# Prefetching the residual sums into the output accumulators during the tail of the hidden-expert phase

A Trainium2 kernel in raw Bass, reviewed for correctness before it was run.

## The reference

~~~python
import math
import jax, jax.numpy as jnp
from jax import lax
import numpy as np
D_MODEL = 2048
BATCH = 1
SEQ = 512
DEPTH = 1
DEC_BATCH = 8
DEC_SEQ = 8
PAST_LEN = 4096
PAGE_SIZE = 128
H_RET = 4
DK_RET = 128
DV_RET = 256
H_GLA = 4
DK_GLA = 128
DV_GLA = 256
GLA_RANK = 16
GLA_TEMP = 16.0
D_MIX = H_RET * DV_RET + H_GLA * DV_GLA
CHUNK = 64
ROPE_BASE = 10000.0
PEER_HEADS = 8
PEER_NKEYS = 128
PEER_DQ = 256
PEER_TOPK = 16
PEER_BLOCK = 128
N_EXPERTS = PEER_NKEYS * PEER_NKEYS
EPS = 1e-6
IN_SPLITS = (H_RET * DK_RET, H_RET * DK_RET, H_RET * DV_RET, H_RET * DV_RET,
             H_GLA * DK_GLA, H_GLA * DK_GLA, H_GLA * DV_GLA, H_GLA * DV_GLA, GLA_RANK)
D_IN = sum(IN_SPLITS)
IN_CUTS = tuple(int(c) for c in np.cumsum(IN_SPLITS)[:-1])
kernel_name = "hymba_retnet_gla_peer_step"
def rmsnorm(x, w):
    xf = x.astype(jnp.float32)
    y = xf * lax.rsqrt(jnp.mean(xf * xf, axis=-1, keepdims=True) + EPS)
    return (y * w.astype(jnp.float32)).astype(x.dtype)
def group_norm_heads(o, w, b):
    mu = jnp.mean(o, axis=-1, keepdims=True)
    var = jnp.mean(jnp.square(o - mu), axis=-1, keepdims=True)
    return (o - mu) * lax.rsqrt(var + EPS) * w.astype(jnp.float32) + b.astype(jnp.float32)
def rms_norm_heads(o, w):
    return o * lax.rsqrt(jnp.mean(o * o, axis=-1, keepdims=True) + EPS) * w.astype(jnp.float32)
def rotary(x, pos):
    d = x.shape[-1]
    freqs = ROPE_BASE ** (-jnp.arange(0, d, 2, dtype=jnp.float32) / d)
    ang = pos[:, None] * freqs[None, :]
    cos = jnp.cos(ang)[None, :, None, :]
    sin = jnp.sin(ang)[None, :, None, :]
    x1, x2 = x[..., : d // 2], x[..., d // 2:]
    return jnp.concatenate([x1 * cos - x2 * sin, x1 * sin + x2 * cos], axis=-1)
def to_chunks(t, c):
    b, l, h, d = t.shape
    return t.reshape(b, l // c, c, h, d).transpose(1, 0, 3, 2, 4)
def from_chunks(t):
    n, b, h, c, d = t.shape
    return t.transpose(1, 0, 3, 2, 4).reshape(b, n * c, h, d)
def retention_chunkwise(q, k, v, s0):
    L = q.shape[1]
    c = math.gcd(L, CHUNK)
    log_g = jnp.log1p(-jnp.exp2(-5.0 - jnp.arange(H_RET, dtype=jnp.float32)))
    idx = jnp.arange(c, dtype=jnp.float32)
    dist = idx[:, None] - idx[None, :]
    causal = dist >= 0
    decay_mask = jnp.where(causal[None], jnp.exp(jnp.maximum(dist, 0.0)[None] * log_g[:, None, None]), 0.0)
    q_decay = jnp.exp((idx + 1.0)[None, :] * log_g[:, None])
    k_decay = jnp.exp((c - 1.0 - idx)[None, :] * log_g[:, None])
    chunk_decay = jnp.exp(c * log_g)
    def step(S, inp):
        qc, kc, vc = inp
        scores = jnp.einsum('bhid,bhjd->bhij', qc, kc) * decay_mask[None]
        inner = jnp.einsum('bhij,bhjv->bhiv', scores, vc)
        cross = jnp.einsum('bhid,bhdv->bhiv', qc, S) * q_decay[None, :, :, None]
        S_new = S * chunk_decay[None, :, None, None] + jnp.einsum(
            'bhjd,bhjv->bhdv', kc * k_decay[None, :, :, None], vc)
        return S_new, inner + cross
    S_fin, o = lax.scan(step, s0, (to_chunks(q, c), to_chunks(k, c), to_chunks(v, c)))
    return from_chunks(o), S_fin
def gla_chunked(q, k, v, log_a, s0):
    L = q.shape[1]
    c = math.gcd(L, CHUNK)
    causal = jnp.tril(jnp.ones((c, c), dtype=bool))
    def step(S, inp):
        qc, kc, vc, lac = inp
        bcum = jnp.cumsum(lac, axis=2)
        diff = bcum[:, :, :, None, :] - bcum[:, :, None, :, :]
        m = causal[None, None, :, :, None]
        decay = jnp.where(m, jnp.exp(jnp.where(m, diff, 0.0)), 0.0)
        A = jnp.sum(qc[:, :, :, None, :] * kc[:, :, None, :, :] * decay, axis=-1)
        inner = jnp.einsum('bhij,bhjv->bhiv', A, vc)
        cross = jnp.einsum('bhid,bhdv->bhiv', qc * jnp.exp(bcum), S)
        b_last = bcum[:, :, -1:, :]
        S_new = S * jnp.exp(b_last[:, :, 0, :])[..., None] + jnp.einsum(
            'bhjd,bhjv->bhdv', kc * jnp.exp(b_last - bcum), vc)
        return S_new, inner + cross
    S_fin, o = lax.scan(step, s0, (to_chunks(q, c), to_chunks(k, c), to_chunks(v, c), to_chunks(log_a, c)))
    return from_chunks(o), S_fin
def mixer_block(x, pos, s_ret0, s_gla0, w_norm_mix, w_in, w_gla_a2, b_gla_a,
                gn_ret_w, gn_ret_b, gn_gla_w, w_out):
    B, L, _ = x.shape
    h = rmsnorm(x, w_norm_mix)
    proj = jnp.einsum('bld,de->ble', h, w_in).astype(jnp.float32)
    q_r, k_r, v_r, g_r, q_g, k_g, v_g, g_g, a_lr = jnp.split(proj, IN_CUTS, axis=-1)
    q_r = rotary(q_r.reshape(B, L, H_RET, DK_RET), pos)
    k_r = rotary(k_r.reshape(B, L, H_RET, DK_RET), pos) * (DK_RET ** -0.5)
    o_r, s_ret = retention_chunkwise(q_r, k_r, v_r.reshape(B, L, H_RET, DV_RET), s_ret0.astype(jnp.float32))
    o_r = group_norm_heads(o_r, gn_ret_w, gn_ret_b).reshape(B, L, H_RET * DV_RET) * jax.nn.silu(g_r)
    log_a = jax.nn.log_sigmoid(jnp.einsum('blr,re->ble', a_lr, w_gla_a2.astype(jnp.float32))
                               + b_gla_a.astype(jnp.float32)) / GLA_TEMP
    q_g = q_g.reshape(B, L, H_GLA, DK_GLA) * (DK_GLA ** -0.5)
    o_g, s_gla = gla_chunked(q_g, k_g.reshape(B, L, H_GLA, DK_GLA), v_g.reshape(B, L, H_GLA, DV_GLA),
                             log_a.reshape(B, L, H_GLA, DK_GLA), s_gla0.astype(jnp.float32))
    o_g = rms_norm_heads(o_g, gn_gla_w).reshape(B, L, H_GLA * DV_GLA) * jax.nn.silu(g_g)
    mix = jnp.concatenate([o_r, o_g], axis=-1).astype(x.dtype)
    return x + jnp.einsum('ble,ed->bld', mix, w_out), s_ret, s_gla
def peer_block(x, w_norm_ffn, w_pq, sub_keys1, sub_keys2, u_tab, v_tab):
    B, L, D = x.shape
    h = rmsnorm(x, w_norm_ffn).reshape(B * L, D)
    T = B * L
    Tp = -(-T // PEER_BLOCK) * PEER_BLOCK
    hb = jnp.pad(h, ((0, Tp - T), (0, 0))).reshape(Tp // PEER_BLOCK, PEER_BLOCK, D)
    def one_block(xb):
        q = jnp.einsum('td,de->te', xb, w_pq).astype(jnp.float32).reshape(
            PEER_BLOCK, PEER_HEADS, 2, PEER_DQ // 2)
        s1 = jnp.einsum('thd,hnd->thn', q[:, :, 0], sub_keys1.astype(jnp.float32))
        s2 = jnp.einsum('thd,hnd->thn', q[:, :, 1], sub_keys2.astype(jnp.float32))
        v1, i1 = lax.top_k(s1, PEER_TOPK)
        v2, i2 = lax.top_k(s2, PEER_TOPK)
        cand_s = (v1[..., :, None] + v2[..., None, :]).reshape(PEER_BLOCK, PEER_HEADS, PEER_TOPK * PEER_TOPK)
        cand_i = (i1[..., :, None] * PEER_NKEYS + i2[..., None, :]).reshape(PEER_BLOCK, PEER_HEADS, PEER_TOPK * PEER_TOPK)
        top_s, sel = lax.top_k(cand_s, PEER_TOPK)
        eidx = jnp.take_along_axis(cand_i, sel, axis=-1)
        gate = jax.nn.softmax(top_s, axis=-1)
        u = u_tab[eidx]
        act = jax.nn.gelu(jnp.einsum('thkd,td->thk', u, xb).astype(jnp.float32), approximate=False)
        return jnp.einsum('thk,thkd->td', (gate * act).astype(xb.dtype), v_tab[eidx])
    out = lax.map(one_block, hb).reshape(Tp, D)[:T].reshape(B, L, D)
    return x + out.astype(x.dtype)
def setup_inputs(seed: int = 0) -> dict:
    key = jax.random.key(seed)
    ks = jax.random.split(key, 20)
    n = jax.random.normal
    f32 = jnp.float32
    return {
        "x_prompt": n(ks[0], (BATCH, SEQ, D_MODEL), f32),
        "x_sample": n(ks[1], (DEC_BATCH, DEC_SEQ, D_MODEL), f32),
        "state_ret": 0.5 * n(ks[2], (DEPTH, DEC_BATCH, H_RET, DK_RET, DV_RET), f32),
        "state_gla": 0.5 * n(ks[3], (DEPTH, DEC_BATCH, H_GLA, DK_GLA, DV_GLA), f32),
        "w_norm_mix": 1.0 + 0.01 * n(ks[4], (DEPTH, D_MODEL), f32),
        "w_in": n(ks[5], (DEPTH, D_MODEL, D_IN), f32) * D_MODEL ** -0.5,
        "w_gla_a2": n(ks[6], (DEPTH, GLA_RANK, H_GLA * DK_GLA), f32) * GLA_RANK ** -0.5,
        "b_gla_a": 0.1 * n(ks[7], (DEPTH, H_GLA * DK_GLA), f32),
        "gn_ret_w": 1.0 + 0.01 * n(ks[8], (DEPTH, H_RET, DV_RET), f32),
        "gn_ret_b": 0.01 * n(ks[9], (DEPTH, H_RET, DV_RET), f32),
        "gn_gla_w": 1.0 + 0.01 * n(ks[10], (DEPTH, H_GLA, DV_GLA), f32),
        "w_out": n(ks[11], (DEPTH, D_MIX, D_MODEL), f32) * D_MIX ** -0.5,
        "w_norm_ffn": 1.0 + 0.01 * n(ks[12], (DEPTH, D_MODEL), f32),
        "w_pq": n(ks[13], (DEPTH, D_MODEL, PEER_HEADS * PEER_DQ), f32) * D_MODEL ** -0.5,
        "sub_keys1": n(ks[14], (DEPTH, PEER_HEADS, PEER_NKEYS, PEER_DQ // 2), f32) * (PEER_DQ // 2) ** -0.5,
        "sub_keys2": n(ks[15], (DEPTH, PEER_HEADS, PEER_NKEYS, PEER_DQ // 2), f32) * (PEER_DQ // 2) ** -0.5,
        "u_tab": n(ks[16], (DEPTH, N_EXPERTS, D_MODEL), f32) * D_MODEL ** -0.5,
        "v_tab": 0.5 * n(ks[17], (DEPTH, N_EXPERTS, D_MODEL), f32),
        "w_norm_final": 1.0 + 0.01 * n(ks[18], (D_MODEL,), f32),
    }
def reference(x_prompt, x_sample, state_ret, state_gla, w_norm_mix, w_in, w_gla_a2, b_gla_a,
              gn_ret_w, gn_ret_b, gn_gla_w, w_out, w_norm_ffn, w_pq, sub_keys1, sub_keys2,
              u_tab, v_tab, w_norm_final):
    Bp, Lp, _ = x_prompt.shape
    Bs, Ls, _ = x_sample.shape
    pos_p = jnp.arange(Lp, dtype=jnp.float32)
    pos_s = PAST_LEN + jnp.arange(Ls, dtype=jnp.float32)
    hp, hs = x_prompt, x_sample
    rp_list, gp_list, rs_list, gs_list = [], [], [], []
    for l in range(DEPTH):
        mix_w = (w_norm_mix[l], w_in[l], w_gla_a2[l], b_gla_a[l], gn_ret_w[l], gn_ret_b[l], gn_gla_w[l], w_out[l])
        zero_r = jnp.zeros((Bp, H_RET, DK_RET, DV_RET), jnp.float32)
        zero_g = jnp.zeros((Bp, H_GLA, DK_GLA, DV_GLA), jnp.float32)
        hp, rp, gp = mixer_block(hp, pos_p, zero_r, zero_g, *mix_w)
        hs, rs, gs = mixer_block(hs, pos_s, state_ret[l], state_gla[l], *mix_w)
        ffn_w = (w_norm_ffn[l], w_pq[l], sub_keys1[l], sub_keys2[l], u_tab[l], v_tab[l])
        hp = peer_block(hp, *ffn_w)
        hs = peer_block(hs, *ffn_w)
        rp_list.append(rp)
        gp_list.append(gp)
        rs_list.append(rs)
        gs_list.append(gs)
    y_prompt = rmsnorm(hp, w_norm_final)
    y_sample = rmsnorm(hs, w_norm_final)
    return (y_prompt, y_sample, jnp.stack(rp_list), jnp.stack(gp_list), jnp.stack(rs_list), jnp.stack(gs_list))
_drawn_inputs = setup_inputs
def setup_inputs(seed=0):
    import zlib
    import numpy as np
    out = dict(_drawn_inputs(seed))
    spreads = {}
    factors = {'gn_ret_w': 131.441,
     'gn_ret_b': 123.162,
     'gn_gla_w': 130.406,
     'w_norm_final': 182.834,
     'w_norm_ffn': 34.981}
    for name, (base, spread) in spreads.items():
        noise = np.random.default_rng([zlib.crc32(name.encode()), seed]).standard_normal(out[name].shape)
        drawn = base * np.exp(spread * noise) if base else spread * noise
        out[name] = __import__('jax').numpy.asarray(drawn.astype(out[name].dtype))
    for name, factor in factors.items():
        out[name] = (out[name] * factor).astype(out[name].dtype)
    return out
~~~

## The kernel before

This version passed the check below.

Parts that the change does not touch are left out, as marked.

~~~python
import math
from contextlib import ExitStack
import numpy as np
import concourse.bass as bass
from concourse import mybir
F32 = mybir.dt.float32
F32R = mybir.dt.float32r
U32 = mybir.dt.uint32
ALU = mybir.AluOpType
ACT = mybir.ActivationFunctionType
AX = mybir.AxisListType
P = 128
D = 2048
KT = D // P
SEQ, NSEQ, LSEQ = 512, 8, 8
NSMP = NSEQ * LSEQ
TILES = SEQ // P + 1
PTILES = TILES - 1
TP = TILES * P
PAST = 4096
EPS = 1e-6
H, DK, DV = 4, 128, 256
RANK, TEMP = 16, 16.0
PROJ = 2 * (2 * H * DK + 2 * H * DV)
NB = 512
KQ = 4
QR, KR, VR, GR, QG, KG, VG, GG = 0, 512, 1024, 2048, 3072, 3584, 4096, 5120
SUB, BLK = 8, 32
LOG_A_MIN = -20.0
EXP_MAX = 80.0
HEADS, NKEYS, TOPK, DQ = 8, 128, 16, 128
HK = HEADS * TOPK
DENSE0 = P
ND = PTILES * P - P
GT = 32
NG = ND // GT
CH = 8
NCH = NKEYS // CH
DT = KT // CH
DS = D // (DT * P)
NGATHER = HK + HK // 2
PLAIN = 3
ROWS = 4
U_ROWS = 3
U_RAW = 3
WIDE = 4
NARROW = TOPK // (WIDE + 1) + 1
AHEAD = 3
KEY_ROWS = 2 * HEADS - 4
GAMMA = [1.0 - 2.0 ** (-5 - h) for h in range(H)]
LINE = 128
# ... lines 52 to 70 left out
class Alloc:
# ... lines 72 to 84 left out
    def sb(self, name, shape, dt=F32):
        return self.ctx.enter_context(self.nc.sbuf_tensor(f"{self.name}_{name}", shape, dt))
    def ps(self, name, shape):
        return self.ctx.enter_context(self.nc.psum_tensor(f"{self.name}_{name}", shape, F32))
    def sem(self, name):
        self.sems.append(self.life.enter_context(self.nc.semaphore(f"{self.name}_{name}")))
        return self.sems[-1]
    def gpsimd_dma_sem(self, name):
        return self.nc.alloc_semaphore(f"{self.name}_{name}")
# ... lines 94 to 121 left out
def project(nc, name, ident, ident_dram, src, w_dram, dst, w_col_dram=None, late=False, squares=None, row=None, small=None,
# ... lines 123 to 125 left out
    with ExitStack() as ctx:
# ... lines 127 to 140 left out
        X = held.x if held is not None else [a.sb(f"x{s}", [P, D]) for s in range(2)]
# ... lines 142 to 217 left out
        def _(sp):
            def load_x(t):
# ... lines 220 to 224 left out
                R = tile_rows(t)
# ... lines 226 to 240 left out
            if small is not None:
                sp.wait_ge(turned, 4 * PTILES)
                sp.wait_ge(squared, PTILES)
                sp.dma_start(sraw, small[0].rearrange("p k n -> p (k n)")).then_inc(small_in, 16)
            if keys is None:
# ... lines 246 to 248 left out
            else:
                for blk in range(1, blocks):
                    for q in range(KQ):
                        load(blk, q)
                    if blk == 1:
                        sp.wait_ge(turned, 4 * TILES)
                        sp.wait_ge(row_stored, 48)
                        sp.dma_start(kt, keys).then_inc(keys_in, 16)
            if own is not None:
                for q in range(2):
# ... lines 259 to 271 left out
            if keys is not None:
                for t in range(TILES):
                    sp.wait_ge(key_found, nth_key(blocks - 1, t) + 1)
                    sp.dma_start(best[t], chosen_keys[t][:]).then_inc(best_stored, 16)
                sp.wait_ge(best_stored, 16 * TILES)
        if row is None and before is not None:
# ... lines 278 to 282 left out
        if row is not None:
            @block.gpsimd
            def _(pool):
# ... lines 286 to 288 left out
                for x in range(2):
                    pool.dma_start(row[1, x * NSMP:(x + 1) * NSMP, :], X[PTILES % 2][0:NSMP, :]).then_inc(row_stored, 16)
                pool.wait_ge(row_stored, 48)
                pool.wait_ge(rows_hi, 4 * TILES)
                before.retire()
        @block.scalar
        def _(act):
# ... lines 296 to 323 left out
            def load_residual(blk, t):
                R = tile_rows(t)
                act.dma_start(resid[t][0:R, :], residual[t * P:t * P + R, bass.ds(blk * NB, NB)]).then_inc(resid_in[t], 16)
            def evacuate(blk, t):
                block_of_t = stage_of(blk, t)
                if t == PTILES:
                    act.wait_ge(bank_done, TILES * blk + t + 1)
                    wait(act, staged, TILES * blk)
                    nc.scalar.copy(low_half[:], acc[t][NSMP:P, :]).then_inc(low_copied, 1)
                elif residual is None:
                    act.wait_ge(bank_done, TILES * blk + t + 1)
# ... lines 335 to 338 left out
                    if late:
                        if isinstance(blk, int) and blk == 0:
                            act.wait_ge(normed, t + 1)
                        nc.scalar.activation(stage[t][:], acc[t][:], ACT.Copy, scale=rstd[:, t:t + 1]).then_inc(staged, 1)
                    else:
                        nc.scalar.copy(stage[t][:], acc[t][:]).then_inc(staged, 1)
                if kept_off_dram(blk):
                    return
# ... lines 347 to 368 left out
            if ident_dram is not None:
                act.dma_start(ident[:], ident_dram).then_inc(ident_in, 16)
            if w_col_dram is not None and not scaled:
                act.dma_start(w_col[:], w_col_dram).then_inc(w_col_in, 16)
# ... lines 373 to 412 left out
            if small is not None:
# ... lines 414 to 420 left out
                act.wait_ge(small_done, 1)
                nc.scalar.copy(sstage[:, 0:SEQ], half[0][0:RANK, :]).then_inc(small_copied, 1)
                nc.scalar.copy(slow, half[1][0:RANK, NSMP:P]).then_inc(small_copied, 1)
                act.wait_ge(small_copied, 2)
# ... lines 425 to 439 left out
            if residual is None:
                for t in range(TILES):
                    act.wait_ge(stored[t], 16 * (blocks if keys is None else 1))
            if small is not None:
                act.wait_ge(small_stored, 16)
        @block.vector
        def _(vec):
# ... lines 447 to 506 left out
            def add_residual(blk, t):
                R = tile_rows(t)
# ... lines 509 to 513 left out
                if t < PTILES:
                    nc.vector.tensor_tensor(stage_of(blk, t), acc[t][:], resid[t][:], ALU.add).then_inc(staged, 1)
                    return
                vec.wait_ge(low_copied, blk + 1)
                nc.vector.tensor_tensor(low_half[:], low_half[:], resid[t][0:R, :], ALU.add).then_inc(rstep, 1)
                vec.wait_ge(rstep, blk + 1)
                nc.vector.tensor_tensor(stage[t][0:R, :], acc[t][0:R, :], low_half[:], ALU.add).then_inc(staged, 1)
            def best_of_keys(blk, tiles):
                if keys is None:
# ... lines 523 to 534 left out
            if not first:
                nc.vector.memset(stage[PTILES][NSMP:P, :], 0.0).then_inc(zeroed, 1)
                split_lo(0, 0)
            if w_col_dram is not None:
# ... lines 539 to 545 left out
            if first:
                nc.vector.memset(stage[PTILES][NSMP:P, :], 0.0).then_inc(zeroed, 1)
            if scaled:
                norm_some(2, TILES)
# ... lines 550 to 572 left out
            if small is not None:
                nc.vector.memset(ones, 1.0).then_inc(diag_set, 1)
                for t in range(TILES):
                    R = tile_rows(t)
# ... lines 577 to 584 left out
                vec.wait_ge(small_copied, 2)
                nc.vector.tensor_tensor(sstage[:, SEQ:SEQ + NSMP], half[1][0:RANK, 0:NSMP], slow, ALU.add).then_inc(small_summed, 1)
                nc.vector.tensor_tensor(sstage[:, 0:SEQ], sstage[:, 0:SEQ], turn[2][0:RANK].rearrange("p a b -> p (a b)"),
                                        ALU.mult).then_inc(small_scaled, 1)
# ... lines 589 to 605 left out
        def _(pe):
# ... lines 607 to 666 left out
            def small_products():
                pe.wait_ge(diag_set, TILES + 1)
                for t in range(TILES):
                    R = tile_rows(t)
# ... lines 671 to 714 left out
def project_and_mix(nc, name, c, ident, own, held, w_dram, out_dram, proj, alr_dram, w_a2, gn, states, new_states, normed, mix, before):
# ... lines 716 to 719 left out
    SMP = PTILES
    INST = 4 * TILES
    R_AT, R_LEN, G_AT, G_LEN = 4, 7, 76, 9
    COLS = 2 * DV
    QK, V = (0, 2048), (1024, 3072)
    with ExitStack() as ctx:
# ... lines 726 to 738 left out
        S = a.sb("S", [P, 2, DV])
# ... lines 740 to 768 left out
        T = a.ps("T", [P, 4, P])
        st = T[:].rearrange("p a b -> p (a b)").rearrange("p (h d) -> p h d", h=2)
        X = a.ps("X", [P, 4 * P])
        sc, zo = X[:, 0:2 * P], X[0:NSMP, 2 * P:4 * P]
        O = a.ps("O", [P, 2, DV])
# ... lines 774 to 830 left out
        def seg(t, kind):
            R = rows(t)
# ... lines 833 to 848 left out
        SLOTS = TILES * units
# ... lines 850 to 869 left out
        def _(sp):
# ... lines 871 to 876 left out
            def load_qk(m):
# ... lines 878 to 885 left out
                R = rows(t)
# ... lines 887 to 901 left out
            def load_v_s(g):
# ... lines 903 to 907 left out
                v_landed(g)
                sp.dma_start(v_s[:].rearrange("p h d -> p (h d)"), proj[SEQ:SEQ + NSMP, at_:at_ + COLS]).then_inc(vs_in, 16)
            def load_norm(g):
                wait(sp, mixed, PTILES * g)
                wait(sp, s_mixed, g)
                at_ = (g % 2) * COLS
# ... lines 914 to 994 left out
        def _(pool):
# ... lines 996 to 1010 left out
            def store_samples(g):
                pool.wait_ge(s_mixed, g + 1)
                pool.dma_start(normed[SEQ:SEQ + NSMP, g * COLS:(g + 1) * COLS], out_s[:]).then_inc(s_stored, 16)
            move_in(0)
            move_in(1)
# ... lines 1016 to 1026 left out
            for s in range(2):
                pool.wait_ge(s8_out[s], 16 * H)
                pool.wait_ge(out_stored[s], 16 * PTILES * 2)
            pool.wait_ge(s_stored, 64)
        @block.scalar
        def _(act):
# ... lines 1033 to 1037 left out
            def evict(blk, t):
                e = TILES * blk + t
                act.wait_ge(bank_done, e + 1)
                if t == SMP:
                    wait(act, staged, TILES * blk)
                    nc.scalar.copy(low_half[:], acc[t][NSMP:P, :]).then_inc(low_copied, 1)
                    return
                stage_free(act, e)
                if blk < gated0:
                    nc.scalar.activation(stage[e % 3][:], acc[t][:], ACT.Copy, scale=rstd[:, t:t + 1]).then_inc(staged, 1)
                else:
                    nc.scalar.activation(stage[e % 3][:], acc[t][:], ACT.Silu, scale=rstd[:, t:t + 1]).then_inc(silued, 1)
            def gate_samples(blk):
                e = TILES * blk + SMP
# ... lines 1052 to 1054 left out
            def copy_qk(m):
                R = rows(tile_of(m))
# ... lines 1057 to 1080 left out
            def copy_kl(m):
                R = rows(tile_of(m))
# ... lines 1083 to 1089 left out
            def squares(m):
# ... lines 1091 to 1096 left out
                if m == INST // 2 + 1:
                    act.wait_ge(mixed, PTILES * 2)
                for h in range(2):
                    x = out_s[:, DV * h:DV * (h + 1)] if smp else O[:, h, :]
                    R = rows(tile_of(m))
# ... lines 1102 to 1106 left out
            def roots(m):
                R = rows(tile_of(m))
# ... lines 1109 to 1164 left out
        def _(vec):
# ... lines 1166 to 1171 left out
            def add_halves(blk):
# ... lines 1173 to 1175 left out
                stage_free(vec, e)
                tt(x, acc[SMP][0:NSMP, :], low_half[:], ALU.add).then_inc(halved, 1)
                if blk < gated0:
                    vec.wait_ge(halved, blk + 1)
# ... lines 1180 to 1254 left out
            def log_decay(m):
                t, j = tile_of(m), m - INST // 2
                W = 2 * rows(t)
# ... lines 1258 to 1267 left out
            def decay_args(m):
# ... lines 1269 to 1273 left out
                else:
                    vec.wait_ge(t_made, t_at["kl", m - 1] + 1)
                    vec.wait_ge(x_made, x_at["scores", m - 1] + 1)
                    wait(vec, o_made, nth(m) if not smp else PTILES * pair(m))
                c3 = h3(cu)
                ref8 = cu.rearrange("p (s i) -> p s i", i=SUB)[:, :, SUB // 2 - 1]
                D = seg(t, "D").rearrange("p (b s j) -> p b s j", s=4, j=BLK)
# ... lines 1281 to 1299 left out
            def weigh(m):
# ... lines 1301 to 1305 left out
                D = seg(t, "D").rearrange("p (b s j) -> p b s j", s=4, j=BLK)
# ... lines 1307 to 1377 left out
            def var_r(m):
                R = rows(tile_of(m))
# ... lines 1380 to 1510 left out
        def _(pe):
# ... lines 1512 to 1544 left out
            def scores_r(m):
                R = rows(tile_of(m))
# ... lines 1547 to 1551 left out
            def make_z(m):
                t, h0 = tile_of(m), first_head(m)
                R = rows(t)
# ... lines 1555 to 1561 left out
            def scores_g(m):
# ... lines 1563 to 1566 left out
                D = seg(t, "D").rearrange("p (h g s j) -> p h g s j", h=2, s=4, j=BLK)
# ... lines 1568 to 1671 left out
def constants():
    f = np.float32
    pos = np.concatenate([np.arange(SEQ), np.tile(PAST + np.arange(LSEQ), NSEQ), np.zeros(TP - SEQ - NSMP)]).astype(f)
# ... lines 1675 to 1742 left out
def turns(eng, body, count):
    body(0)
    with eng.Fori(1, count - 1) as i:
        body(i)
    body(count - 1)
class Weights:
    def __init__(self, nc, a, un):
        self.nc, self.un = nc, un
        self.big, self.w_in = [a.sb(f"big{n}", [P, NKEYS * GT]) for n in range(2)], a.sem("w_in")
        self.W = self.big[0][:, 0:CH * ND].rearrange("p (e t) -> p e t", t=ND)
        self.G = self.big[1][:, 0:CH * ND].rearrange("p (g e t) -> p g e t", e=CH, t=GT)
        self.hid = [a.sb(f"hid{s}", [P, ND]) for s in range(2)]
        self.hid_stored = [a.sem(f"hid_stored{s}") for s in range(2)]
        self.weighed, self.gated, self.hi_done, self.lo_done = (
            a.sem(x) for x in ("weighed", "gated", "w_hi_done", "w_lo_done"))
        self.rows = a.sb("first_rows", [P, U_ROWS * D])
        at = nc.sbuf_base - U_ROWS * D * 4
        self.hi, self.lo = ([nc.alloc_sbuf_tensor_at(f"w_{name}0", [P, CH, ND], F32R, offset=at + n * CH * ND * 4)]
                            for n, name in enumerate(("hi", "lo")))
    def widen(self, a):
        self.hi.append(a.sb("w_hi1", [P, CH, ND], F32R))
        self.lo.append(a.sb("w_lo1", [P, CH, ND], F32R))
    def half(self, h):
        return slice(CH // 2 * h, CH // 2 * (h + 1))
    def weigh(self, vec, c, e):
        if e == 0:
            vec.wait_ge(self.w_in, 32 * (c + 1))
        w = self.W[:, e].rearrange("p (g t) -> p g t", t=GT)
        self.nc.vector.tensor_tensor(w, w, self.G[:, :, e], ALU.mult).then_inc(
            self.gated if e % (CH // 2) == CH // 2 - 1 else self.weighed, 1)
    def split_hi(self, act, c, s, h):
        act.wait_ge(self.gated, 2 * c + h + 1)
        if c > 0:
            wait(act, self.un.done, self.un.all_done(DS * (c - 1)))
        e = self.half(h)
        self.nc.scalar.copy(self.hi[s][:, e, :], self.W[:, e]).then_inc(self.hi_done, 1)
    def split_lo(self, vec, c, s, h):
        vec.wait_ge(self.hi_done, 2 * c + h + 1)
        if c > 0:
            wait(vec, self.un.done, self.un.all_done(DS * (c - 1)))
        e = self.half(h)
        self.nc.vector.tensor_tensor(self.lo[s][:, e, :], self.W[:, e], self.hi[s][:, e, :].bitcast(F32),
                                     ALU.subtract).then_inc(self.lo_done, 1)
def load_chunk(sp, big, w_in, hidden, G, c):
    at = bass.ds(c, 1)
    sp.dma_start(big[0][:, 0:CH * ND], hidden[at].rearrange("c p a t -> (c p) (a t)")).then_inc(w_in, 16)
    sp.dma_start(big[1][:, 0:CH * ND], G[at].rearrange("c p g a t -> (c p) (g a t)")).then_inc(w_in, 16)
def experts_hidden(nc, name, c, ident, un, wt, u_units, v_units, h_hi, h_lo, hidden, queries, keys, best, u_rows, h_rows, h_weight, expert_ids, dots, gates0, G, before):
    HS = 2 * HEADS
    CW = WIDE * TOPK
    C2 = CW + (TOPK - WIDE) * NARROW
    B, groups = 4, ND // 4
    starts, steps = [1, 6, 11, 22, 33], [1, 1, 2, 2, 2]
    first_gather, first_gate, after_gates = 12, 45, NKEYS - 7
    order = [0, PTILES] + list(range(1, PTILES))
    def gathers(n):
        spread = [(0, 0), (first_gather, 0), (first_gate, 42), (NKEYS - 3, NGATHER)]
        for (n0, g0), (n1, g1) in zip(spread, spread[1:]):
            if n0 <= n < n1:
                return range(g0 + (g1 - g0) * (n - n0) // (n1 - n0), g0 + (g1 - g0) * (n + 1 - n0) // (n1 - n0))
        return range(0)
    def step_at(n):
        for t in range(TILES):
# ... lines 1806 to 1813 left out
    with ExitStack() as ctx:
# ... lines 1815 to 1857 left out
        def _(sp):
# ... lines 1859 to 1863 left out
            def load_q(t):
                wait(sp, turned, t)
                R, at = tile_rows(order[t]), P * order[t]
                sp.dma_start(q[0:R, :], queries[at:at + R, D - NB:D]).then_inc(q_in, 16)
            def load_best(t):
                wait(sp, candidates_made, t)
                sp.dma_start(found_keys[:, :, 0:KEY_ROWS, :], best[order[t]]).then_inc(best_in, 16)
            load_q(0)
            sp.dma_start(kt, keys[:, KEY_ROWS:HS, :]).then_inc(keys_in, 16)
            load_best(0)
            un.load(sp, 2, 0, u_units, 2)
            sp.dma_start(iota[:], c["iota"]).then_inc(const_in, 16)
            for n in range(2):
                sp.dma_start(h_row[n][:], h_rows[n]).then_inc(const_in, 16)
            sp.dma_start(row[0], h_weight.partition_broadcast(P)).then_inc(weight_in, 16)
            for n in range(NKEYS):
                s = n % 2
                if n + U_RAW < NKEYS:
                    un.load(sp, n + U_RAW, 0, u_units, n + U_RAW)
                elif n + 2 >= NKEYS:
                    un.load(sp, n + 2, s, v_units, n + 2 - NKEYS)
                if n == NKEYS - 4:
                    for x in range(2):
                        sp.wait_ge(g_stored[x], 16 * NG // 2)
                        sp.wait_ge(hid_stored[x], 16 * CH // 2)
                    load_chunk(sp, big, wt.w_in, hidden, G, 0)
                t, j = step_at(n)
                if n == 0:
                    load_q(1)
                if j == 1 and t + 2 < TILES:
                    load_q(t + 2)
                if j == 1 and t + 1 < TILES:
                    load_best(t + 1)
                for k in gate_groups(n - 2):
                    if (k + 1) * B % GT == 0:
                        store_group((k + 1) * B // GT - 1)
                sp.wait_ge(gelus, n + 1)
                sp.dma_start(hidden[n // CH, :, n % CH, :], act_out[s][:]).then_inc(hid_stored[s], 16)
        @block.gpsimd
        def _(pool):
            before.retire()
            pool.wait_ge(const_in, 48)
            pool.wait_ge(ids_set, 1)
            pool.wait_ge(h_weighed, 2)
            def gather(g):
                wait(pool, row_used, g - U_ROWS + 1)
                pool.sem_inc(carried, 1)
                pool.indirect_dma_start(row[g % U_ROWS], None, u_rows,
                                        bass.IndirectOffsetOnAxis(expert_ids[:, g:g + 1], 0)).then_inc(row_in[g % U_ROWS], 16)
            for n in range(NKEYS):
                for g in gathers(n):
# ... lines 1915 to 1969 left out
        def _(act):
# ... lines 1971 to 2003 left out
            for n in range(NKEYS):
# ... lines 2005 to 2007 left out
                if n == NKEYS - 2:
                    act.wait_ge(row_used, NGATHER)
                    nc.scalar.activation(dots[:], dots[:], ACT.Gelu).then_inc(dot_gelu, 1)
                if n == NKEYS - 1:
                    for h in range(2):
# ... lines 2013 to 2036 left out
        def _(vec):
# ... lines 2038 to 2132 left out
            def dot(g):
                vec.wait_ge(row_in[g % U_ROWS], 16 * (g // U_ROWS + 1))
                r = row[g % U_ROWS]
                v.tensor_tensor_reduce(r, r, h_row[g % 3 // 2][:], 1.0, 0.0, mult, ALU.add,
                                       dots[:, g:g + 1]).then_inc(row_used, 1)
            def firsts_hots(k):
                wait(vec, made, k - 1)
# ... lines 2140 to 2143 left out
            for n in range(NKEYS):
# ... lines 2145 to 2161 left out
                if n == NKEYS - 2:
                    for e in range(CH):
                        wt.weigh(vec, 0, e)
                    vec.wait_ge(dot_gelu, 1)
                    v.tensor_tensor(dots[:], dots[:], gates0[:], mult).then_inc(weighted, 1)
                if n == NKEYS - 1:
                    for h in range(2):
# ... lines 2169 to 2171 left out
class Gathers:
    def __init__(self, nc, a, table, expert_ids, per):
        self.nc, self.table, self.ids, self.per = nc, table, expert_ids, per
        self.row = [a.sb(f"row{s}", [P, D]) for s in range(ROWS)]
        self.id = [a.sb(f"id{j}", [P, 1], U32) for j in range(per)]
        self.row_in = [a.gpsimd_dma_sem(f"row_in{s}") for s in range(ROWS)]
        self.ids_set, self.row_used, self.carried = a.sem("ids_set"), a.sem("row_used"), a.sem("gather_carried")
    def set_id(self, pool, i, j):
        self.nc.gpsimd.tensor_copy(self.id[j][:], self.ids[:, bass.ds(self.per * i + j, 1)]).then_inc(self.ids_set, 1)
    def gather(self, pool, i, j):
        pool.wait_ge(self.ids_set, self.per * i + j + 1)
        wait(pool, self.row_used, self.per * i + j - ROWS + 1)
        pool.sem_inc(self.carried, 1)
        pool.indirect_dma_start(self.row[j % ROWS][:], None, self.table,
                                bass.IndirectOffsetOnAxis(self.id[j][:], 0)).then_inc(self.row_in[j % ROWS], 16)
    def wait_row(self, vec, i, j):
        vec.wait_ge(self.row_in[j % ROWS], 16 * (self.per // ROWS) * i + 16 * (j // ROWS + 1))
        return self.row[j % ROWS]
def outputs(nc, name, un, wt, v_units, hidden, G, v_rows, expert_ids, dots, acc, accg, sums, w_row, y, before, shared):
    mult = ALU.mult
    HC = CH // 2
    DTILES = PTILES - 1
    with ExitStack() as ctx:
        a = Alloc(nc, ctx, name, last=True)
        un.turn_to(NKEYS, DTILES)
        gat = Gathers(nc, a, v_rows, expert_ids, NGATHER // (NCH // 2))
        big, w_in = wt.big, wt.w_in
        junk, half, norm_w = big[0][:, 0:D], big[1][0:NSMP, 0:D], gat.row[0]
        wt.widen(a)
        W_hi, W_lo, w_lo_done = wt.hi, wt.lo, wt.lo_done
        w_op = a.sb("w_op", [P, gat.per])
        mean, root, rstd, tmp, ss = (a.sb(n, [P, TILES]) for n in ("mean", "root", "rstd", "tmp", "ss"))
        part = a.sb("part", [P, DTILES])
        vp = [a.ps(f"vp{b}", [P, NB]) for b in range(2 * DTILES)]
        hi = [x.rearrange("p k n -> p (k n)").rearrange("p (e d) -> p e d", d=NB) for x in un.hi]
        lo = [x.rearrange("p k n -> p (k n)").rearrange("p (e d) -> p e d", d=NB) for x in un.lo]
        added, w_set, cleared = (a.sem(x) for x in ("added", "w_set", "cleared"))
        sums_in, first_in, sample_in, table_in = (a.sem(x) for x in ("sums_in", "first_in", "sample_in", "table_in"))
        norm_in, squared, parts_done, moved, summed, meaned, rooted, done, stored, dstep = (
            a.sem(x) for x in ("norm_in", "squared", "parts_done", "moved", "summed", "meaned", "rooted", "done", "stored", "dstep"))
        block = ctx.enter_context(nc.Block())
        T = NCH // 2
        QB = D // NB
        def unit(i, s, j):
            return DS * (2 * i + s) + j
        def is_last(i, s):
            return 2 * i + s == NCH - 1
        def rows_of(i, s, j):
            if is_last(i, s):
                counts = (2, 2, 1, 2, 2, 2, 1, 0)
                at = gat.per // 2 + sum(counts[:j])
                return range(at, at + counts[j])
            return range(3 * (DS * s + j) // 2, 3 * (DS * s + j + 1) // 2)
        @block.sync
        def _(sp):
            for n in range(2, DS * NCH):
                un.load(sp, NKEYS + n, n % 2, v_units, n)
            sp.wait_ge(gat.row_used, NGATHER - 2)
            sp.dma_start(norm_w[:], w_row.partition_broadcast(P)).then_inc(norm_in, 16)
            sp.wait_ge(done, 1)
            sp.dma_start(y[0:P, :], accg[0][:]).then_inc(stored, 16)
            for t in range(DTILES):
                sp.wait_ge(done, 2 + t)
                sp.dma_start(y[(t + 1) * P:(t + 2) * P, :], acc[t][:]).then_inc(stored, 16)
            sp.wait_ge(done, 2 + DTILES)
            sp.dma_start(y[SEQ:SEQ + NSMP, :], accg[1][0:NSMP, :]).then_inc(stored, 16)
            sp.wait_ge(stored, 16 * TILES)
        @block.gpsimd
# ... lines 2240 to 2256 left out
        def _(act):
            def load_w(c, x):
                act.wait_ge(w_lo_done, 2 * c)
                if c == 1:
                    for s in range(2):
                        act.wait_ge(wt.hid_stored[s], 16 * NKEYS // 2)
                src = (hidden[c].rearrange("p a t -> p (a t)"), G[c].rearrange("p g a t -> p (g a t)"))[x]
                act.dma_start(big[x][:, 0:CH * ND], src).then_inc(w_in, 16)
            def body(i):
                for s in range(2):
                    for j in range(DS):
                        if not (is_last(i, s) and j == DS - 1):
                            un.split_hi(act, NKEYS + unit(i, s, j) + 1, (j + 1) % 2)
                        if j < 2 and not is_last(i, s):
                            load_w(2 * i + s + 1, j)
                        if j in (5, 7) and not is_last(i, s):
                            wt.split_hi(act, 2 * i + s + 1, 1 - s, (j - 5) // 2)
            def square(x, to):
                R, cols = x.shape[0], x.shape[1]
                return nc.scalar.activation(junk[0:R, 0:cols], x, ACT.Square, accum_out=to)
            def roots(n, rows, at):
                act.wait_ge(meaned, n)
                nc.scalar.activation(root[0:rows, at], mean[0:rows, at], ACT.Sqrt).then_inc(rooted, 1)
            act.dma_start(accg[0][:], sums[0:P, :]).then_inc(first_in, 16)
            act.dma_start(accg[1][0:NSMP, :], sums[SEQ:SEQ + NSMP, :]).then_inc(sample_in, 16)
            for t in range(DTILES):
                act.dma_start(acc[t][:], sums[(t + 1) * P:(t + 2) * P, :]).then_inc(sums_in, 16)
            for i in range(T):
                body(i)
            act.wait_ge(w_lo_done, 2 * NCH)
            act.wait_ge(cleared, 2)
            act.wait_ge(added, DTILES * (QB * NCH - 1))
            for t in range(DTILES):
                square(acc[t][:, 0:D - NB], part[:, t:t + 1]).then_inc(parts_done, 1)
                act.wait_ge(parts_done, t + 1)
            nc.scalar.activation(root[:, 2:TILES], part[:], ACT.Sqrt).then_inc(table_in, 1)
            act.wait_ge(gat.row_used, NGATHER)
            nc.scalar.copy(half, accg[1][NSMP:P, :]).then_inc(moved, 1)
            square(accg[0][:], ss[:, 0:1]).then_inc(squared, 1)
            act.wait_ge(squared, 1)
            act.wait_ge(summed, 1)
            square(accg[1][0:NSMP, :], ss[0:NSMP, 1:2]).then_inc(squared, 1)
            act.wait_ge(squared, 2)
            act.wait_ge(table_in, 1)
            roots(1, P, slice(0, 2))
            for t in range(DTILES):
                act.wait_ge(added, DTILES * (QB * NCH - 1) + t + 1)
                square(acc[t][:, D - NB:D], ss[:, 2 + t:3 + t]).then_inc(squared, 1)
                act.wait_ge(squared, 3 + t)
            roots(2, P, slice(2, TILES))
        @block.vector
        def _(vec):
            v, d = nc.vector, Steps(vec, dstep)
            def add(c, q, first=False):
                for t in range(DTILES):
                    k = DTILES * (QB * c + q) + t
                    vec.wait_ge(un.done, NKEYS + DTILES * (DS * c + 2 * q + 1) + t + 1)
                    if first:
                        vec.wait_ge(sums_in, 16 * DTILES)
                    else:
                        wait(vec, added, k + 1 - DTILES * QB)
                    o = acc[t][:, NB * q:NB * (q + 1)]
                    v.tensor_tensor(o, o, vp[DTILES * (q % 2) + t][:], ALU.add).then_inc(added, 1)
            def gathered(i, j):
                r = gat.wait_row(vec, i, j)
                wait(vec, gat.row_used, gat.per * i + j)
                o = accg[j % 3 // 2]
                if i == j == 0:
                    vec.wait_ge(first_in, 16)
                if i == 0 and j == 2:
                    vec.wait_ge(sample_in, 16)
                    vec.wait_ge(cleared, 2)
                v.scalar_tensor_tensor(o[:], r[:], w_op[:, j:j + 1], o[:], mult, ALU.add).then_inc(gat.row_used, 1)
            def mean_square(at):
                v.tensor_scalar(mean[:, at], ss[:, at], 1.0 / D, EPS, mult, ALU.add).then_inc(meaned, 1)
# ... lines 2332 to 2335 left out
            def scale(x, n):
                R = x.shape[0]
                v.scalar_tensor_tensor(x, x, rstd[0:R, n:n + 1], norm_w[0:R, :], mult, mult).then_inc(done, 1)
            def body(i):
                wait(vec, gat.row_used, gat.per * i)
                v.tensor_scalar(w_op[:], dots[:, bass.ds(gat.per * i, gat.per)], 1.0, None, mult).then_inc(w_set, 1)
                vec.wait_ge(w_set, i + 1)
                for s in range(2):
                    c = 2 * i + s
                    for j in range(DS):
# ... lines 2346 to 2356 left out
                        for x in rows_of(i, s, j):
                            gathered(i, x)
            v.memset(accg[1][NSMP:P, :], 0.0).then_inc(cleared, 1)
            v.memset(ss[:], 0.0).then_inc(cleared, 1)
            for i in range(T):
                body(i)
            vec.wait_ge(moved, 1)
            v.tensor_tensor(accg[1][0:NSMP, :], accg[1][0:NSMP, :], half, ALU.add).then_inc(summed, 1)
            vec.wait_ge(squared, 2)
            mean_square(slice(0, 2))
            add(NCH - 1, QB - 1)
            rsqrt(1, slice(0, 2))
            vec.wait_ge(squared, TILES)
            vec.wait_ge(parts_done, DTILES)
            d(v.tensor_tensor(ss[:, 2:TILES], ss[:, 2:TILES], part[:], ALU.add))
            d.wait()
# ... lines 2373 to 2380 left out
        def _(pe):
            mm = nc.tensor.matmul
            for c in range(NCH):
                s = c % 2
                for j in range(DS):
# ... lines 2386 to 2389 left out
                    for t in range(DTILES):
                        if h == 0:
                            wait(pe, added, DTILES * (QB * c + q - 2) + t + 1)
                        o, at = vp[DTILES * (q % 2) + t], slice(t * P, (t + 1) * P)
                        for k in range(HC):
# ... lines 2395 to 2404 left out
def build(nc, x, w, consts, keys, tables, states, outs):
    def scratch(name, shape):
        return nc.dram_tensor(name, shape, F32, kind="Internal").ap()
# ... lines 2408 to 2413 left out
    with ExitStack() as ctx:
        def sb(name, shape, dt=F32, on=ctx):
            return on.enter_context(nc.sbuf_tensor(name, shape, dt))
# ... lines 2417 to 2423 left out
        with ExitStack() as early:
            tiles = [sb(f"x{s}", [P, D], F32, early) for s in range(2)]
            norm_cols = ctx.enter_context(nc.sbuf_tensor("norm_cols", [P, KT], F32, side="right"))
            held, ahead = (Held(shared, name, raw, whi, wlo, tiles, norm_cols) for name in ("held", "ahead"))
            with ExitStack() as inputs:
                own = InputRows(shared, lambda name, shape, dt=F32: sb(name, shape, dt, inputs), whi, wlo)
                first, _ = project(nc, "in_proj", ident, consts["ident"], x, w["in"], proj, w_col_dram=w["norm_mix"], late=True,
                        small=(w["alr"], alr), own=own, held=held)
                mixer, mix_landed = project_and_mix(nc, "mixer", consts, ident, own, held, w["in"], w["out"], proj, alr, w["a2"], w["gn"], states,
                                outs["states"], normed, mix, first)
                first.release()
            out_proj, sums_landed = project(nc, "out_proj", ident, None, mix, w["out"], sums, squares=squares, residual=x, first=True,
                                            held=held, then=(ahead, w["pq"], w["norm_ffn_cols"]), rstd_all=rstd_all, begin=1,
                                            before=mixer, landed=mix_landed)
            mixer.release()
            expert_ids, gates0, dots = (ctx.enter_context(nc.sbuf_tensor(name, [P, NGATHER], dt, side="right"))
                                        for name, dt in (("expert_ids", U32), ("gates0", F32), ("dots", F32)))
            rows = ctx.enter_context(ExitStack())
            ctx.enter_context(nc.sbuf_tensor("dense_offset", [P, 104], F32, side="right"))
            dense = [rows.enter_context(nc.sbuf_tensor(f"dense_{p}", [P, KT, ND], F32R, side="right")) for p in ("hi", "lo")]
            to_keys, _ = project(nc, "queries", ident, None, sums, w["pq"], queries, w_col_dram=w["norm_ffn_cols"], squares=squares, row=h_rows,
                    dense=dense, first=True, held=ahead, rstd_all=rstd_all, un=un, u_units=tables["u_units"],
                    keys=keys, best=best, begin=2, before=out_proj, landed=sums_landed)
            out_proj.release()
        with rows:
            wt = Weights(nc, shared, un)
            first_table = experts_hidden(nc, "hidden", consts, ident, un, wt, tables["u_units"], tables["v_units"], *dense, hidden, queries, keys, best, tables["u_rows"], h_rows,
                           w["norm_ffn"], expert_ids, dots, gates0, G, to_keys)
            to_keys.release()
        acc, accg = [sb(f"acc{t}", [P, D]) for t in range(PTILES - 1)], [sb(f"accg{x}", [P, D]) for x in range(2)]
        outputs(nc, "outputs", un, wt, tables["v_units"], hidden, G, tables["v_rows"], expert_ids, dots, acc, accg, sums,
                w["norm_final"], outs["y"], first_table, shared)
        first_table.release()
def kernel(**inputs):
    import concourse.bacc as bacc
    from concourse.bass_utils import run_bass_kernel_spmd
    nc = bacc.Bacc("TRN2", target_bir_lowering=False, num_devices=1)
    g = {k: np.asarray(v) for k, v in inputs.items()}
    arrays = {}
    def put(name, array):
        arrays[name] = np.ascontiguousarray(array)
        return nc.dram_tensor(name, arrays[name].shape, mybir.dt.from_np(arrays[name].dtype), kind="ExternalInput").ap()
    def out(name, shape):
        return nc.dram_tensor(name, shape, F32, kind="ExternalOutput").ap()
    def blocks(m):
        return m.reshape(KQ, KT // KQ, P, -1, NB).transpose(3, 0, 2, 1, 4)
    x = np.zeros((TP, D), np.float32)
    x[:SEQ] = g["x_prompt"][0]
    x[SEQ:SEQ + NSMP] = g["x_sample"].reshape(NSMP, D)
    columns = np.concatenate([np.arange(at, at + n) for at, n in
                              ((QR, GR - QR), (QG, GG - QG), (GR, H * DV), (GG, H * DV))])
# ... lines 2475 to 2511 left out
~~~

## The change

The output phase used to begin by loading its five accumulator tiles from the `sums` scratch in DRAM, on the scalar queue. The change issues those loads from the sync queue near the end of `experts_hidden`, once every first-table row has been used, so that the data is already on its way when `outputs` starts. `Weights` holds address-pinned views of the place where `acc` and `accg` will later be allocated. It also holds the three semaphores that carry the completions across the phase boundary.

~~~diff
--- before.py
+++ after.py
@@ -1754,12 +1754,21 @@
         self.hid = [a.sb(f"hid{s}", [P, ND]) for s in range(2)]
         self.hid_stored = [a.sem(f"hid_stored{s}") for s in range(2)]
         self.weighed, self.gated, self.hi_done, self.lo_done = (
             a.sem(x) for x in ("weighed", "gated", "w_hi_done", "w_lo_done"))
+        self.sums_in, self.first_in, self.sample_in = (a.sem(x) for x in ("sums_in", "first_in", "sample_in"))
         self.rows = a.sb("first_rows", [P, U_ROWS * D])
         at = nc.sbuf_base - U_ROWS * D * 4
         self.hi, self.lo = ([nc.alloc_sbuf_tensor_at(f"w_{name}0", [P, CH, ND], F32R, offset=at + n * CH * ND * 4)]
                             for n, name in enumerate(("hi", "lo")))
+        *self.acc, a0, a1 = [nc.alloc_sbuf_tensor_at(f"sums_of_{t}", [P, D], F32, offset=nc.sbuf_base + t * D * 4)
+                             for t in range(PTILES + 1)]
+        self.accg = [a0, a1]
+    def load_sums(self, sp, sums):
+        sp.dma_start(self.accg[0][:], sums[0:P, :]).then_inc(self.first_in, 16)
+        sp.dma_start(self.accg[1][0:NSMP, :], sums[SEQ:SEQ + NSMP, :]).then_inc(self.sample_in, 16)
+        for t in range(PTILES - 1):
+            sp.dma_start(self.acc[t][:], sums[(t + 1) * P:(t + 2) * P, :]).then_inc(self.sums_in, 16)
     def widen(self, a):
         self.hi.append(a.sb("w_hi1", [P, CH, ND], F32R))
         self.lo.append(a.sb("w_lo1", [P, CH, ND], F32R))
     def half(self, h):
@@ -1786,9 +1795,9 @@
 def load_chunk(sp, big, w_in, hidden, G, c):
     at = bass.ds(c, 1)
     sp.dma_start(big[0][:, 0:CH * ND], hidden[at].rearrange("c p a t -> (c p) (a t)")).then_inc(w_in, 16)
     sp.dma_start(big[1][:, 0:CH * ND], G[at].rearrange("c p g a t -> (c p) (g a t)")).then_inc(w_in, 16)
-def experts_hidden(nc, name, c, ident, un, wt, u_units, v_units, h_hi, h_lo, hidden, queries, keys, best, u_rows, h_rows, h_weight, expert_ids, dots, gates0, G, before):
+def experts_hidden(nc, name, c, ident, un, wt, u_units, v_units, h_hi, h_lo, hidden, queries, keys, best, u_rows, h_rows, h_weight, expert_ids, dots, gates0, G, sums, before):
     HS = 2 * HEADS
     CW = WIDE * TOPK
     C2 = CW + (TOPK - WIDE) * NARROW
     B, groups = 4, ND // 4
@@ -1881,8 +1890,11 @@
                 if n + U_RAW < NKEYS:
                     un.load(sp, n + U_RAW, 0, u_units, n + U_RAW)
                 elif n + 2 >= NKEYS:
                     un.load(sp, n + 2, s, v_units, n + 2 - NKEYS)
+                if n == NKEYS - 2:
+                    sp.wait_ge(row_used, NGATHER)
+                    wt.load_sums(sp, sums)
                 if n == NKEYS - 4:
                     for x in range(2):
                         sp.wait_ge(g_stored[x], 16 * NG // 2)
                         sp.wait_ge(hid_stored[x], 16 * CH // 2)
@@ -2186,9 +2198,9 @@
                                 bass.IndirectOffsetOnAxis(self.id[j][:], 0)).then_inc(self.row_in[j % ROWS], 16)
     def wait_row(self, vec, i, j):
         vec.wait_ge(self.row_in[j % ROWS], 16 * (self.per // ROWS) * i + 16 * (j // ROWS + 1))
         return self.row[j % ROWS]
-def outputs(nc, name, un, wt, v_units, hidden, G, v_rows, expert_ids, dots, acc, accg, sums, w_row, y, before, shared):
+def outputs(nc, name, un, wt, v_units, hidden, G, v_rows, expert_ids, dots, acc, accg, w_row, y, before, shared):
     mult = ALU.mult
     HC = CH // 2
     DTILES = PTILES - 1
     with ExitStack() as ctx:
@@ -2205,9 +2217,9 @@
         vp = [a.ps(f"vp{b}", [P, NB]) for b in range(2 * DTILES)]
         hi = [x.rearrange("p k n -> p (k n)").rearrange("p (e d) -> p e d", d=NB) for x in un.hi]
         lo = [x.rearrange("p k n -> p (k n)").rearrange("p (e d) -> p e d", d=NB) for x in un.lo]
         added, w_set, cleared = (a.sem(x) for x in ("added", "w_set", "cleared"))
-        sums_in, first_in, sample_in, table_in = (a.sem(x) for x in ("sums_in", "first_in", "sample_in", "table_in"))
+        sums_in, first_in, sample_in, table_in = wt.sums_in, wt.first_in, wt.sample_in, a.sem("table_in")
         norm_in, squared, parts_done, moved, summed, meaned, rooted, done, stored, dstep = (
             a.sem(x) for x in ("norm_in", "squared", "parts_done", "moved", "summed", "meaned", "rooted", "done", "stored", "dstep"))
         block = ctx.enter_context(nc.Block())
         T = NCH // 2
@@ -2276,12 +2288,8 @@
                 return nc.scalar.activation(junk[0:R, 0:cols], x, ACT.Square, accum_out=to)
             def roots(n, rows, at):
                 act.wait_ge(meaned, n)
                 nc.scalar.activation(root[0:rows, at], mean[0:rows, at], ACT.Sqrt).then_inc(rooted, 1)
-            act.dma_start(accg[0][:], sums[0:P, :]).then_inc(first_in, 16)
-            act.dma_start(accg[1][0:NSMP, :], sums[SEQ:SEQ + NSMP, :]).then_inc(sample_in, 16)
-            for t in range(DTILES):
-                act.dma_start(acc[t][:], sums[(t + 1) * P:(t + 2) * P, :]).then_inc(sums_in, 16)
             for i in range(T):
                 body(i)
             act.wait_ge(w_lo_done, 2 * NCH)
             act.wait_ge(cleared, 2)
@@ -2447,12 +2455,12 @@
             out_proj.release()
         with rows:
             wt = Weights(nc, shared, un)
             first_table = experts_hidden(nc, "hidden", consts, ident, un, wt, tables["u_units"], tables["v_units"], *dense, hidden, queries, keys, best, tables["u_rows"], h_rows,
-                           w["norm_ffn"], expert_ids, dots, gates0, G, to_keys)
+                           w["norm_ffn"], expert_ids, dots, gates0, G, sums, to_keys)
             to_keys.release()
         acc, accg = [sb(f"acc{t}", [P, D]) for t in range(PTILES - 1)], [sb(f"accg{x}", [P, D]) for x in range(2)]
-        outputs(nc, "outputs", un, wt, tables["v_units"], hidden, G, tables["v_rows"], expert_ids, dots, acc, accg, sums,
+        outputs(nc, "outputs", un, wt, tables["v_units"], hidden, G, tables["v_rows"], expert_ids, dots, acc, accg,
                 w["norm_final"], outs["y"], first_table, shared)
         first_table.release()
 def kernel(**inputs):
     import concourse.bacc as bacc
~~~

## The check

The check is the build for the chip, then a run in the instruction-level simulator with its race detector on. The run must end, and the outputs must be finite and agree with the reference within bounds. The ways it can end:

A. it passes
B. a data race: two accesses to the same memory (SBUF, PSUM or DRAM) that nothing orders, a PSUM bank conflict among them
C. a semaphore race: a wait that different increments can meet, or an increment or clear that is not ordered with a wait and can change what the wait sees
D. deadlock or hang: instructions wait on each other for ever, whether the build finds the cycle, the simulator stops, or the run times out
E. NaN or inf turns up in an output or on the way
F. wrong values: finite, but they differ from the reference by more than the check allows
G. a read of memory that was never written or still holds another tile's data, or an access out of bounds
H. the build refuses the kernel: no space, an operand or instruction that the hardware rules do not allow, or a check of the builder such as low-precision accumulation
I. the chip stops the program with an error

## The review, before the run

**Addresses.** The views start at `nc.sbuf_base`, directly after `first_rows`, in the order acc0, acc1, acc2, accg0, accg1, at `t * D * 4` = 8192 bytes apart. `range(PTILES + 1)` gives 5, and the starred target takes 3 + 2. In `build`, `sb(acc0..2)` and then `sb(accg0..1)` are allocated after the locals of `experts_hidden` are gone, so the left base is the same again. Order and sizes match. Preceding sizes such as 16384, 1536 and 24576 leave no visible alignment gap. This assumes `alloc_sbuf_tensor_at` does not move `sbuf_base`; the existing `hi`/`lo` views cannot settle that, since they end exactly at the base.

**Overlap with the right side.** The views take 40960 bytes. `outputs` later fits about 57 KiB of its own (four 8 KiB rows plus two 12 KiB split buffers) above the same region. The dense tensors take 48 KiB from the right, so the views end below them.

**Overlap with locals of `experts_hidden`.** This place deserves the least trust, because the allocation list is not shown. Each class of local must be dead when sync passes `sp.wait_ge(row_used, NGATHER)` at n = 126.
- `h_row`: read by `dot`, which increments `row_used` on completion. 192 dots against a wait of 192 covers the last one.
- Gate tiles (queries, keys, candidates, hots): they feed the G groups. At n = 124 sync already waited `g_stored[x] >= 16 * NG // 2` = 96 on both semaphores, which is all 12 groups.
- Index work for the first and sample tiles: it leads through `ids_set`, gather, `row_in` and dot to `row_used`. The `gates0` writes come earlier on the vector engine, which completes in order.
- A third raw unit buffer, if local: its last unit would be 125. Sync waited `gelus >= 126` at n = 125, after the matmuls and splits of 125. Units 128 and 129 go to slots 0 and 1.
- `first_rows`, `big` and `hid` lie below the base. `act_out` appears to be `hid`, and the gather rows appear to be `first_rows`.

What remains after that wait includes unit splits, gelu into `act_out`, `weigh` on `big`, and `dots`/`gates0` on the right side. None of these visibly uses the region.

**Deadlock.** Gathers end at n = 124 (`(NKEYS - 3, NGATHER)`). The scalar engine already waits for 192 at its own n = 126, and vector waits `dot_gelu` there, so all dots precede that block. Sync issues the load of unit 128 before the new wait. Held back are only the stores of hidden 126 and 127 and the load of unit 129. The gelu of 126 needs the store of 124, already issued. No cycle is visible.

**Semaphores.** `first_in` gets 16 and is waited at 16. `sample_in` gets 16 and is waited at 16. `sums_in` gets 3 × 16 and is waited at `16 * DTILES` = 48. They belong to `shared`, like `w_in`, so retiring the hidden phase does not clear them. Sync's new wait on `row_used` comes before its existing waits on `gelus` in the same block, so a later clear is no less ordered than before. Three more semaphores are alive during `experts_hidden`; the total is not visible.

**Consumers.** Vector waits before its first use of `accg[0]`, the rows `0:NSMP` of `accg[1]` and each `acc`. The scalar engine reads them only behind `added` and `row_used`, which vector increments after those waits. The memset of `accg[1][NSMP:P]` touches other partitions than the DMA into `0:NSMP`.

**DRAM.** `sums` was written in `out_proj`, and the queries phase receives `sums_landed`. Nothing visible writes it later.

**Names, dtypes, numerics.** `row_used` is in scope for sync. `sums` is a new parameter; a hidden local of that name would break it, but nothing suggests one. Dtypes and arithmetic are unchanged, and the DMAs are plain fp32 copies.

Chances: A 0.78, B 0.09, C 0.02, D 0.03, E 0.01, F 0.02, G 0.01, H 0.04, I 0.00.

Forecast: A

## The result

The version read memory that it had not written, or went out of bounds.

~~~text
RuntimeError: Attempt to read data for sbuf tensor accg0 (id: 175) accessed memory that's potentially conflicting with
  - sums_of_3_11164 (line 1763, 
~~~

## The repair

A later version passed the same check. Against the failing version:

~~~diff
--- before.py
+++ after.py
@@ -2452,20 +2452,20 @@
             to_keys, _ = project(nc, "queries", ident, None, sums, w["pq"], queries, w_col_dram=w["norm_ffn_cols"], squares=squares, row=h_rows,
                     dense=dense, first=True, held=ahead, rstd_all=rstd_all, un=un, u_units=tables["u_units"],
                     keys=keys, best=best, begin=2, before=out_proj, landed=sums_landed)
             out_proj.release()
         with rows:
             wt = Weights(nc, shared, un)
             first_table = experts_hidden(nc, "hidden", consts, ident, un, wt, tables["u_units"], tables["v_units"], *dense, hidden, queries, keys, best, tables["u_rows"], h_rows,
                            w["norm_ffn"], expert_ids, dots, gates0, G, sums, to_keys)
             to_keys.release()
-        acc, accg = [sb(f"acc{t}", [P, D]) for t in range(PTILES - 1)], [sb(f"accg{x}", [P, D]) for x in range(2)]
-        outputs(nc, "outputs", un, wt, tables["v_units"], hidden, G, tables["v_rows"], expert_ids, dots, acc, accg,
+        sb("sums_space", [P, (PTILES + 1) * D])
+        outputs(nc, "outputs", un, wt, tables["v_units"], hidden, G, tables["v_rows"], expert_ids, dots, wt.acc, wt.accg,
                 w["norm_final"], outs["y"], first_table, shared)
         first_table.release()
 def kernel(**inputs):
     import concourse.bacc as bacc
     from concourse.bass_utils import run_bass_kernel_spmd
     nc = bacc.Bacc("TRN2", target_bir_lowering=False, num_devices=1)
     g = {k: np.asarray(v) for k, v in inputs.items()}
     arrays = {}
     def put(name, array):
~~~

## Why

The fault is one piece of memory under two tensor names, with the write under one and the read under the other.

**The write.** The change makes five views in `Weights`: `*self.acc, a0, a1 = [nc.alloc_sbuf_tensor_at(f"sums_of_{t}", ...`. Counted from the hunk header, this is line 1763, the line in the tool's message. `range(PTILES + 1)` yields t = 0 to 4. The starred target takes t = 0, 1 and 2, so `a0` is `sums_of_3`, and that is `wt.accg[0]`. `load_sums` then fills it with `sp.dma_start(self.accg[0][:], sums[0:P, :])`.

**The read.** `build` went on allocating new tensors: `[sb(f"acc{t}", [P, D]) ...]` and `[sb(f"accg{x}", [P, D]) ...]`. `outputs` received these, not the views. The change also removed the scalar-queue loads, which had been the only writes that filled the new tensors with the sums. Apart from the memset of `accg[1][NSMP:P, :]`, the first visible access that remained to each of them reads it.

The first visible reader of `accg0` is the vector engine. `rows_of(0, 0, 0)` is `range(0, 1)`, so `gathered(0, 0)` picks `o = accg[0]`. It waits `first_in` and then runs `scalar_tensor_tensor(o[:], r[:], ..., o[:], ...)`, which takes `o` as an input. The other visible readers of `accg[0]` come later, behind `row_used` or `done`. The message does not name the instruction, so this placing rests on the code.

**The arithmetic.** `sums_of_3` starts at the base plus 3 × 8192 = 24576 bytes. `accg0` follows `acc0`, `acc1` and `acc2` of 8192 bytes each, so by the code it has the same offset, provided `acc0` starts at that base. The message agrees to the extent that it names this pair. The simulator held those bytes as belonging to `sums_of_3`, and refused a read of them through `accg0`. The semaphore wait orders the two accesses but does not change the owner.

The older alias in the same class did not trip this. `wt.hi` and `wt.lo` lie over `first_rows`, but they are written and later taken up in `outputs` through the same objects: `W_hi, W_lo, w_lo_done = wt.hi, wt.lo, wt.lo_done`.

**The repair.** The argument change from `acc, accg` to `wt.acc, wt.accg` removes the fault: `outputs` now reads and updates through the tensors that the DMA wrote. `sb("sums_space", [P, (PTILES + 1) * D])` does not answer the message itself. It keeps 5 × 8192 = 40960 bytes reserved, so that what `outputs` allocates next does not land on the views. Dropping the old `acc`/`accg` line goes with both. The prefetch, its wait on `row_used` and its semaphores are untouched, and the repaired version passed with them.

If the two layouts agreed, as the code says, the repair satisfies the simulator's ownership rule and moves no data. It also lessens a real weakness: writer and readers now take their addresses from the same tensors. The reservation `sums_space` must still come to lie over the views.

**Not settled.** The message is cut off, so any further conflicting tensor is not shown, and neither are the two start addresses. Nor is it shown whether the failing version would have given right values with this check lifted (not run).

## On a chip

Probably only the checker objects. The Trainium skill's page "SBUF — State Buffer" describes an operand as a start address with step and count pairs, so a name plays no part on the chip, and the vector engine waits for the full `first_in` count before it reads. This holds only if `accg0` and `sums_of_3` start at the same byte, and likewise the other four pairs, which the code's arithmetic gives if the base is the same but no run shows; otherwise the sums would be read from the wrong place.

## The review in hindsight

The review missed the fault, giving G 0.01. The step that went wrong follows "Order and sizes match." under Addresses. That comparison is right as far as the printed code shows, but the review then treated equal addresses as making the views and the later `acc` and `accg` the same buffer. Under Consumers, "Vector waits before its first use of `accg[0]`" is also right, but it closed the matter with ordering alone. It never asked whether the simulator lets one tensor be read on the strength of a write to another.

The printed code held what was needed, together with ending G of the check, which names memory that "still holds another tile's data". `load_sums` writes `self.accg[0]`, `gathered` reads the `accg` that `build` makes with `sb(f"accg{x}", [P, D])`, and the diff deletes the loads that had filled those tensors. Listing writers and readers by tensor object gives `accg0` a reader but no write of its sums. The review did mention the `hi`/`lo` alias, but only to ask about `sbuf_base`; it did not notice that this alias keeps one object from write to read.

Its longest section went to overlap with locals of `experts_hidden`. The later version keeps the same prefetch and wait and passed, so that worry did not materialise there.

## What to carry to other kernels

When a load moves to an earlier phase through an address-pinned view, list for each buffer the tensor object that is written and the one that is read. Addresses that agree by the code and a semaphore wait did not satisfy this simulator: it refused a read through a second tensor over the same bytes. Pass the written view on to its consumers, and reserve its space with an allocation that nothing reads. Check as well that this allocation lies over the view, and that every earlier use of those bytes has ended before the early load is issued.
